# A change to a kernel

A Trainium2 kernel in raw Bass. Each change is traced through the code before it is run; then its result is given, and at the end why.

## The inputs

From the reference program:

~~~python
D_MODEL = 2048
BATCH = 1
SEQ = 256
DEPTH = 1
MEM_LEN = 256
GRID_W = 64
N_MIXERS = 4
GROUP_W = D_MODEL // N_MIXERS
ML_HEADS = 4
ML_DH = GROUP_W // ML_HEADS
ML_CHUNK = 64
ML_CONV = 3
HG_HEADS = 4
HG_DK = GROUP_W // HG_HEADS
HG_CHUNK = 16
FN_GROUPS = 4
FN_CH = GROUP_W // FN_GROUPS
NA_HEADS = 8
NA_DH = GROUP_W // NA_HEADS
NA_KH = 8
NA_KW = 16
XA_HEADS = 4
XA_DH = D_MODEL // XA_HEADS
MOE_GROUPS = 4
MOE_PER_GROUP = 8
MOE_EXPERTS = MOE_GROUPS * MOE_PER_GROUP
MOE_TOPK = 2
MOE_FF = D_MODEL // 4
MOE_BLOCK = 128
EPS = 1e-6
F32 = jnp.float32
IN_SIZES = (GROUP_W, GROUP_W, GROUP_W, GROUP_W, 4 * ML_HEADS,
            GROUP_W, GROUP_W, GROUP_W, GROUP_W, GROUP_W,
            GROUP_W,
            GROUP_W, GROUP_W, GROUP_W)
IN_W = 13 * GROUP_W + 4 * ML_HEADS
kernel_name = 'hybrid_parallel_heads_hmoe_encoder'
_drawn_inputs = setup_inputs
def setup_inputs(seed: int = 0) -> dict:
    key = jax.random.key(seed)
    ks = jax.random.split(key, 24)
    nrm = lambda k, shape, scale: jax.random.normal(k, shape, F32) * scale
    gain = lambda k, shape: 1.0 + 0.02 * jax.random.normal(k, shape, F32)
    gate_base = jnp.tile(jnp.concatenate([jnp.zeros((ML_HEADS,), F32), jnp.linspace(3.0, 6.0, ML_HEADS, dtype=F32)]), 2)
    dsc = D_MODEL ** -0.5
    return {
        'x': nrm(ks[0], (BATCH, SEQ, D_MODEL), 1.0),
        'mem': nrm(ks[1], (BATCH, MEM_LEN, D_MODEL), 1.0),
        'norm_mix': gain(ks[2], (DEPTH, D_MODEL)),
        'norm_cross': gain(ks[3], (DEPTH, D_MODEL)),
        'norm_ffn': gain(ks[4], (DEPTH, D_MODEL)),
        'norm_final': gain(ks[5], (D_MODEL,)),
        'norm_mem': gain(ks[6], (D_MODEL,)),
        'w_in': nrm(ks[7], (DEPTH, D_MODEL, IN_W), dsc),
        'mlstm_conv': nrm(ks[8], (DEPTH, ML_CONV, 2 * GROUP_W), ML_CONV ** -0.5),
        'mlstm_gate_bias': gate_base[None, :] + nrm(ks[9], (DEPTH, 4 * ML_HEADS), 0.1),
        'hgrn_lower_bound': nrm(ks[10], (DEPTH, GROUP_W), 0.1),
        'na_rpb': nrm(ks[11], (DEPTH, NA_HEADS, 2 * NA_KH - 1, 2 * NA_KW - 1), 0.05),
        'group_gain': gain(ks[12], (DEPTH, D_MODEL)),
        'w_out': nrm(ks[13], (DEPTH, D_MODEL, D_MODEL), dsc),
        'xa_wq': nrm(ks[14], (DEPTH, D_MODEL, D_MODEL), dsc),
        'xa_wk': nrm(ks[15], (DEPTH, D_MODEL, D_MODEL), dsc),
        'xa_wv': nrm(ks[16], (DEPTH, D_MODEL, D_MODEL), dsc),
        'xa_wo': nrm(ks[17], (DEPTH, D_MODEL, D_MODEL), dsc),
        'moe_router_group': nrm(ks[18], (DEPTH, D_MODEL, MOE_GROUPS), dsc),
        'moe_router_expert': nrm(ks[19], (DEPTH, D_MODEL, MOE_EXPERTS), dsc),
        'moe_w1': nrm(ks[20], (DEPTH, MOE_EXPERTS, D_MODEL, MOE_FF), dsc),
        'moe_w3': nrm(ks[21], (DEPTH, MOE_EXPERTS, D_MODEL, MOE_FF), dsc),
        'moe_w2': nrm(ks[22], (DEPTH, MOE_EXPERTS, MOE_FF, D_MODEL), MOE_FF ** -0.5),
    }
def setup_inputs(seed=0):
    import zlib
    import numpy as np
    out = dict(_drawn_inputs(seed))
    spreads = {}
    factors = {'norm_cross': 8.0, 'norm_final': 7.543, 'norm_mem': 8.0, 'na_rpb': 2.695, 'norm_ffn': 8.0}
    for name, (base, spread) in spreads.items():
        noise = np.random.default_rng([zlib.crc32(name.encode()), seed]).standard_normal(out[name].shape)
        drawn = base * np.exp(spread * noise) if base else spread * noise
        out[name] = jnp.asarray(drawn.astype(out[name].dtype))
    for name, factor in factors.items():
        out[name] = (out[name] * factor).astype(out[name].dtype)
    return out
~~~

## The kernel

This version passes the check below. Parts that the changes do not touch are left out, as marked.

~~~python
from contextlib import ExitStack
import numpy as np
import concourse.bass as bass
from concourse import mybir
ALU = mybir.AluOpType
ACT = mybir.ActivationFunctionType
AX = mybir.AxisListType
F32 = mybir.dt.float32
I32 = mybir.dt.int32
U32 = mybir.dt.uint32
U8 = mybir.dt.uint8
F32R = mybir.dt.float32r
P = 128
D = 2048
KT = D // P
T = 256
NT = T // P
GW = 512
NH = 4
CH = 4
NCH = KT // CH
RING_A = 4
FF = 512
# ... lines 24 to 34 stand in the diff
EPS = 1e-6
GRID_W = 64
# ... lines 37 to 84 left out
    before = (c[:, None] < c[None, :]) * 1.0
# ... lines 86 to 89 left out
class Arena:
    def __init__(self, tensor):
        self.t = tensor
    def __call__(self, kib, *shape, parts=P):
        a = int(round(kib * 256))
        n = int(np.prod(shape))
        v = self.t[0:parts, a:a + n]
        if len(shape) == 2:
            v = v.rearrange("p (a b) -> p a b", b=shape[1])
        if len(shape) == 3:
            v = v.rearrange("p (a b c) -> p a b c", b=shape[1], c=shape[2])
        if len(shape) == 4:
            v = v.rearrange("p (a b c d) -> p a b c d", b=shape[1], c=shape[2], d=shape[3])
        return v
def flat(v):
    if len(v.shape) == 3:
        return v.rearrange("p a b -> p (a b)")
    return v.rearrange("p a b c -> p (a b c)")
# ... lines 108 to 111 left out
def program(nc, ins, out, dbg=None):
    dbg = dbg or {}
    with ExitStack() as ctx:
        def sb(name, shape, dt=F32):
            return ctx.enter_context(nc.sbuf_tensor(name, shape, dt))
# ... lines 117 to 129 stand in the diff
        h = arena(0, NT, D)
        ring_a = [arena(16 + 8 * i, CH, 512) for i in range(RING_A)]
        w_lo = [at_r(f"w_lo{i}", 16 + 8 * i, [P, CH, 512]) for i in range(RING_A)]
        w_hi = [[at_r(f"w_hi{n}{i}", kib + 4 * i, [P, CH // 2, 512]) for i in range(4)] for n, kib in enumerate((0, 168))]
        split = {G_IN: (at_r("x_hi", 64, [P, KT, T]), at_r("x_lo", 48, [P, KT, T])),
                 G_WO: (at_r("y_hi", 136, [P, KT, T]), at_r("y_lo", 64, [P, KT, T])),
# ... lines 136 to 185 left out
        qT = arena(80, KT, T)
        xp = [arena(128 + 2 * i, NT, T) for i in range(XA_H)]
# ... lines 188 to 197 stand in the diff
        routec = arena(80, 2 * P + SLOTS + 1)
        before, ones, iota, iotap = (routec[:, 0:P], routec[:, P:2 * P], routec[:, 2 * P:2 * P + SLOTS],
                                     routec[:, 2 * P + SLOTS:])
# ... lines 201 to 209 left out
        hit0, hit1, hit, rank = small(NT, NE), small(NT, NE), small(NT, NE), small(3, NE)
        hits, n_first, n_over, st_first, st_over, st_gap, blocks, blk_in, rtmp = [small(NE) for _ in range(9)]
        ftmp = small(NT, 8)
# ... lines 213 to 222 stand in the diff
        def bank(b, *shape):
            w = int(np.prod(shape))
            vv = ps[:, b, 0:w]
            if len(shape) == 2:
                return vv.rearrange("p (a b) -> p a b", b=shape[1])
            if len(shape) == 3:
                return vv.rearrange("p (a b c) -> p a b c", b=shape[1], c=shape[2])
# ... lines 230 to 236 stand in the diff
                  "conv_dve", "silu_act", "gate_pe", "gate_dve", "gate_act", "ml_pe_s", "ml_pe_m", "ml_arg",
                  "ml_w", "ml_sw", "ml_pv", "ml_den", "ml_y", "fn_pe", "fn_act", "fn_dve",
                  "hp_act", "hp_dve", "h_sub", "h_exp", "h_mulq", "h_mulk", "h_pe", "h_cp", "h_o", "h_oev",
# ... lines 240 to 251 stand in the diff
        def split_chunk(g, i):
            return (g * NCH + i, w_hi[0]) if g < G_IN else ((g - G_WO + G_IN) * NCH + i, w_hi[1])
        def dense_chunk(g, i):
            if g < G_IN:
                w, c0 = ins["w_in"][0], W_IN[g][2]
            else:
                base = G_IN + 4 * ((g - G_IN) // 4)
                w, c0 = ins[w_src[base]][0], 512 * (g - base)
# ... lines 260 to 270 stand in the diff
            for n, name in enumerate(["norm_mix", "norm_cross", "norm_ffn", "norm_mem", "group_gain"]):
                src = ins[name] if name == "norm_mem" else ins[name][0]
# ... lines 273 to 278 stand in the diff
                    c = g * NCH + i
                    if c >= RING_A:
                        sp.wait_ge(S["chunk_used"], c - RING_A + 1)
                    sp.dma_start(ring_a[i], dense_chunk(g, i)).then_inc(s_ring[i], 16)
            for g in range(4):
                load_dense(g)
                if g == 0:
                    with nc.allow_non_contiguous_dma(reason="gate columns"):
                        sp.dma_start(wg, ins["w_in"][0][:, G_COL:G_COL + 16].rearrange("(c p) n -> p c n", p=P)).then_inc(S["wg_in"], 16)
                        sp.dma_start(gbias, ins["mlstm_gate_bias"][0].rearrange("(k h) -> h k", h=NH)).then_inc(S["gbias_in"], 16)
                    sp.dma_start(mixc, ins["c_mix"]).then_inc(S["cmix_in"], 16)
                    sp.dma_start(arena(188.25, 5 * 256), ins["c_dft"]).then_inc(S["cdft_in"], 16)
# ... lines 291 to 304 stand in the diff
                load_dense(g)
            sp.wait_ge(S["xs_o"], XA_H)
            with nc.allow_non_contiguous_dma(reason="router columns"):
# ... lines 308 to 338 stand in the diff
                sp.wait_ge(S["fin_dve"], j + 1)
                sp.dma_start(out[0, j * P:(j + 1) * P, :], res[:, j, :]).then_inc(S["out_done"], 16)
            sp.wait_ge(S["out_done"], 16 * NT)
        @block.gpsimd
        def _(pool):
# ... lines 344 to 355 left out
            for m in range(NA_H // 2 * NT):
# ... lines 357 to 363 left out
                for g in range(2):
                    r = 2 * j + 1 - g
                    for u in range(2):
# ... lines 367 to 369 left out
                        pool.dma_start(nbias[m % 2][g * 64:(g + 1) * 64, u, :].rearrange("p (a w) -> p a w", w=GRID_W),
                                       src).then_inc(S["bias_in0" if m % 2 == 0 else "bias_in1"], 16)
        @block.tensor
        def _(pe):
            mm = nc.tensor.matmul
            def turn(n, src, scales, part=range(KT // 2)):
                for kk in part:
# ... lines 377 to 379 left out
                    o_ = bank(4 + kk % 4, 2, NT, P)
# ... lines 381 to 385 left out
            def turn_split(n, src, scales, part=range(KT // 2)):
                for kk in part:
# ... lines 388 to 391 left out
                    o_ = bank(4 + kk % 4, 2, NT, P)
# ... lines 393 to 404 left out
            def dense_split(g, feature_major, act, part=range(NCH)):
                b0 = 2 * (g % 2)
                a_hi, a_lo = act
                for i in part:
# ... lines 409 to 412 left out
                    for c in range(CH):
# ... lines 414 to 417 left out
                        if feature_major:
                            for n in range(4):
                                o_ = ps[:, b0 + n // 2, (n % 2) * T:(n % 2 + 1) * T]
# ... lines 421 to 424 left out
                        else:
                            for j in range(NT):
                                o_, rows_ = ps[:, b0 + j, :], slice(j * P, (j + 1) * P)
# ... lines 428 to 482 left out
            def ml_values(hd):
                for w in range(2):
# ... lines 485 to 488 left out
                    o_ = bank(7 if w == 0 else 5, NT, P + 1)
                    parts = [(0, 0, 0, True, True), (1, 1, 0, True, False), (1, 2, 1, False, True)] if w == 0 else \
# ... lines 491 to 580 left out
            for m in range(NA_H // 2 * NT):
# ... lines 582 to 587 left out
                for u in range(2):
                    o_ = ps[:, 4 + 3 * u, 0:T]
# ... lines 590 to 667 left out
            pe.wait_ge(S["wr_in"], 32)
# ... lines 669 to 672 left out
            pe.wait_ge(S["route_in"], 16)
            pe.wait_ge(S["r_dve"], 3)
            o_ = bank(5, 3, NE)
            mm(o_[:, 0, :], before, hit[:, 0, :], start=True, stop=True)
            mm(o_[:, 1, :], before, hit[:, 1, :], start=True, stop=False)
            mm(o_[:, 1, :], ones, hit[:, 0, :], start=False, stop=True)
            mm(o_[:, 2, :], ones, hits, start=True, stop=True).then_inc(S["r_pe"], 1)
            pe.wait_ge(S["tab_dve"], 1)
            for k_ in range(KT):
# ... lines 682 to 688 stand in the diff
            pe.wait_ge(S["r_dve"], 4)
            mm(ps[0:1, 6, 0:P], eid, ident[:], start=True, stop=True)
            mm(ps[0:1, 6, P:2 * P], ost, ident[:], start=True, stop=True).then_inc(S["r_pe"], 1)
            pe.wait_ge(S["tab_dve"], 2)
            for s in range(SLOTS // P):
# ... lines 694 to 751 stand in the diff
            n = 0
            for s in range(SLOTS // P):
                for kk in range(4):
                    if n >= 4:
                        pe.wait_ge(S["c_act" if n % 2 == 0 else "c_dve"], (n - 4) // 2 + 2)
                    for u in range(4):
                        k_ = 4 * kk + u
                        last = mm(ps[:, 4 + n % 4, u * P:(u + 1) * P], ysT[:, k_, s * P:(s + 1) * P], ident[:], start=True, stop=True)
                    last.then_inc(S["c_tp"], 1)
# ... lines 761 to 773 left out
        def _(act):
# ... lines 775 to 784 left out
            def rsqrt(w):
# ... lines 786 to 788 left out
                fn(st[:, 24:24 + w], st[:, 16:16 + w], ACT.Exp, scale=-0.5).then_inc(S["rs_act"], 1)
# ... lines 790 to 803 left out
            def high(g, part):
                for i in part:
# ... lines 806 to 809 left out
                    for u in range(2):
                        fn(hi_ring[(2 * n + u) % 4][:], ring_a[i][:, 2 * u:2 * u + 2, :], ACT.Copy).then_inc(S["w_hi"], 1)
            def dense_out(g, dst, scale=1.0):
                act.wait_ge(S["chunk_used"], NCH * (g + 1))
                fn(dst, ps[:, 2 * (g % 2), :] if len(dst.shape) == 2 else bank(2 * (g % 2), NH, P), ACT.Copy, scale=scale).then_inc(S["proj_a"], 1)
            def w_in_out(g, name, fm, _, scale):
# ... lines 816 to 822 left out
                if g == 2:
                    act.wait_ge(S["conv_dve"], 1)
                    fn(flat(buf["q"]), flat(buf["q"]), ACT.Silu).then_inc(S["silu_act"], 1)
                    act.wait_ge(S["conv_dve"], 2)
                    fn(flat(buf["k"]), flat(buf["k"]), ACT.Silu).then_inc(S["silu_act"], 1)
# ... lines 828 to 906 left out
            fn(y[:, 0, GW:2 * GW], ps[:, 4, :], ACT.Copy).then_inc(S["h_oev"], 1)
            rsqrt(NT * NH)
            rsqrt(NT)
            for m in range(NA_H // 2 * NT):
# ... lines 911 to 919 left out
                fn(npt.rearrange("p u s t -> p (u s t)"), ps[:, 5, :], ACT.Copy).then_inc(S["na_tev"], 1)
# ... lines 921 to 946 left out
            def xa_turned(hd):
                act.wait_ge(S["xs_t"], hd + 1)
                fn(flat(xpt[hd]), ps[:, 4 + hd, :], ACT.Copy).then_inc(S["xs_tev"], 1)
            def xa_out_hi(hd):
                b0 = 2 * (hd % 2)
                act.wait_ge(S["xs_o"], hd + 1)
                fn(split[G_XO][0][:, 4 * hd:4 * hd + 4, :].rearrange("p c t -> p (c t)"), flat(ps[:, b0:b0 + 2, :]), ACT.Copy).then_inc(S["xs_oa"], 1)
# ... lines 954 to 975 left out
            turned(1, xT, 2, part=range(6, 8))
# ... lines 977 to 979 left out
            for j in range(NT):
# ... lines 981 to 1043 stand in the diff
            for s in range(SLOTS // P):
                for kk in range(4):
                    if n % 2 == 0:
                        act.wait_ge(S["c_tp"], n + 2)
                        fn(ys[:, s, kk * 512:(kk + 1) * 512], ps[:, 4 + n % 4, :], ACT.Copy).then_inc(S["c_act"], 1)
                    n += 1
            for j in range(NT):
                act.wait_ge(S["c_add"], 4 * (j + 1))
                fn(arena(104, D), h[:, j, :], ACT.Square, accum_out=st[:, 0:1]).then_inc(S["sq_act"], 1)
                rsqrt(1)
        @block.vector
        def _(dve):
# ... lines 1056 to 1061 left out
            def rsqrt(w, inv):
                calls[0] += 1
                ss, var, r, t_ = st[:, 0:w], st[:, 8:8 + w], st[:, 24:24 + w], st[:, 32:32 + w]
                V.tensor_scalar(var, ss, inv, EPS, ALU.mult, ALU.add).then_inc(S["var_dve"], 1)
# ... lines 1066 to 1096 left out
            def low(g, part):
                for i in part:
                    n, hi_ring = split_chunk(g, i)
                    for u in range(2):
                        dve.wait_ge(S["w_hi"], 2 * n + u + 1)
                        V.tensor_tensor(w_lo[i][:, 2 * u:2 * u + 2, :], ring_a[i][:, 2 * u:2 * u + 2, :],
                                        hi_ring[(2 * n + u) % 4][:].bitcast(F32), ALU.subtract).then_inc(S["w_lo"], 1)
            def dense_out(g, dst, scale=1.0):
                dve.wait_ge(S["chunk_used"], NCH * (g + 1))
                src = ps[:, 2 * (g % 2) + 1, :] if len(dst.shape) == 2 else bank(2 * (g % 2) + 1, NH, P)
                (V.tensor_copy(dst, src) if scale == 1.0 else V.tensor_scalar(dst, src, scale, None, ALU.mult)).then_inc(S["proj_b"], 1)
            def dense_add(g, n):
                dve.wait_ge(S["chunk_used"], NCH * (g + 1))
                for j in range(NT):
                    hv = h[:, j, GW * n:GW * (n + 1)]
                    V.tensor_tensor(hv, ps[:, 2 * (g % 2) + j, :], hv, ALU.add).then_inc(S["proj_a" if j == 0 else "proj_b"], 1)
# ... lines 1113 to 1121 left out
            def w_in_out(g, name, fm, _, scale):
# ... lines 1123 to 1132 left out
                if g == 1:
                    dve.wait_ge(S["proj_a"], 2)
                    dve.wait_ge(S["proj_b"], 2)
                    for n, (raw, dst) in enumerate((("mq", "q"), ("mk", "k"))):
# ... lines 1137 to 1140 left out
                        for c in range(NH):
                            o_, i_ = buf[dst][:, c, 1:T], buf[raw][:, c, 0:T - 1]
                            last = V.scalar_tensor_tensor(o_, i_, tap(0, c), o_, ALU.mult, ALU.add)
                        step(last)
                        for c in range(NH):
                            o_, i_ = buf[dst][:, c, 0:T - 1], buf[raw][:, c, 1:T]
# ... lines 1147 to 1157 left out
                if g == 5:
# ... lines 1159 to 1162 left out
                    V.tensor_tensor_scan(gb[:, 0, :], gone[0:NH, :], lf[:, 0, :], 0.0, ALU.mult, ALU.add)
                    step(V.tensor_tensor_scan(gb[:, 1, ::-1], gone[0:NH, :], lf[:, 1, ::-1], 0.0, ALU.mult, ALU.add))
                    step(V.tensor_tensor(gr[:, 0:2, :], gt[:, 0::2, :], gb, ALU.subtract))
                    V.tensor_tensor_scan(gm[:, 0, :], gr[:, 0, :], gr[:, 0, :], 0.0, ALU.max, ALU.max)
                    step(V.tensor_tensor_scan(gm[:, 1, ::-1], gr[:, 1, ::-1], gr[:, 1, ::-1], 0.0, ALU.max, ALU.max))
# ... lines 1168 to 1173 stand in the diff
            dve.wait_ge(S["ts_pe"], 8)
            row_scale()
            den, rden = st[:, 44:48].rearrange("p (w j) -> p w j", w=2), st[:, 48:52].rearrange("p (w j) -> p w j", w=2)
            def ml_weights(hd):
                dve.wait_ge(S["ml_pe_m"], hd + 1)
                for w in range(2):
                    if hd >= 1:
                        dve.wait_ge(S["ml_w"], 2 * hd - 1 + w)
                    V.tensor_tensor(marg[w].rearrange("p (j t) -> p j t", j=NT), bank(6, 2, NT, P)[:, w], bc_mid(tri[w], NT),
                                    ALU.add).then_inc(S["ml_arg"], 1)
# ... lines 1184 to 1222 left out
            V.tensor_copy(fa[:, 1].rearrange("p g c n -> p (g c n)"), flat(ps[:, 6:8, :])).then_inc(S["fn_dve"], 1)
# ... lines 1224 to 1232 left out
            for w, name in enumerate(("hff", "hfb")):
# ... lines 1234 to 1236 left out
                V.tensor_tensor(flat(htmp), flat(he[w]), f, ALU.subtract).then_inc(S["hp_dve"], 1)
                for c in range(NH):
                    o_, i_ = hb[w][:, c, :], he[w][:, c, :]
                    if w == 1:
                        o_, i_ = o_[:, ::-1], i_[:, ::-1]
# ... lines 1242 to 1244 left out
            V.tensor_tensor(flat(hqk[1]), flat(buf["hff"]), flat(buf["hfb"]), ALU.add).then_inc(S["hp_dve"], 1)
# ... lines 1246 to 1274 left out
            def scores(s):
# ... lines 1276 to 1279 left out
                if lev == HG_LEVELS - 1:
                    o_ = decay_to[:, w, :, P:2 * P] if w == 0 else decay_to[:, w, :, 0:P]
# ... lines 1282 to 1402 left out
            dve.wait_ge(S["route_in"], 16)
# ... lines 1404 to 1435 left out
            V.tensor_tensor(vdif, fmax8[:, :, 1], fmax8[:, :, 0], ALU.subtract).then_inc(S["r_dve"], 1)
# ... lines 1437 to 1443 left out
            V.tensor_tensor(hits, hit[:, 0, :], hit[:, 1, :], ALU.add).then_inc(S["r_dve"], 1)
# ... lines 1445 to 1471 left out
            def selection(sel, scale0, scale1):
                for j in range(NT):
                    V.tensor_scalar(sel[:, j, :], iota, slot0[:, j:j + 1], scale0[:, j:j + 1], ALU.is_equal, ALU.mult)
                    step(V.tensor_scalar(sel_t, iota, slot1[:, j:j + 1], scale1[:, j:j + 1], ALU.is_equal, ALU.mult))
                    last = V.tensor_tensor(sel[:, j, :], sel[:, j, :], sel_t, ALU.add)
                    if j < NT - 1:
                        step(last)
# ... lines 1479 to 1486 stand in the diff
                step(V.tensor_tensor(blocks, blocks, rtmp, ALU.add))
            step(V.tensor_tensor_scan(blk_in, one32, blocks, 0.0, ALU.mult, ALU.add))
            step(V.tensor_scalar(rtmp, blk_in, iotap, None, ALU.is_le))
            step(V.tensor_reduce(eid, rtmp, AX.X, ALU.add))
            step(V.tensor_scalar(eid, eid, float(NE - 1), None, ALU.min))
# ... lines 1492 to 1497 left out
            V.tensor_scalar(ost, ost, float(SLOTS), None, ALU.min).then_inc(S["r_dve"], 1)
# ... lines 1499 to 1503 left out
            V.memset(xsT[:, :, SLOTS:], 0.0).then_inc(S["g_dve"], 1)
            dve.wait_ge(S["r_pe"], 3)
            V.tensor_copy(table[0:1, 0:NE], st_first[0:1, :])
            V.tensor_copy(table[0:1, 32:64], ps[0:1, 6, 0:32])
            V.tensor_copy(table[0:1, 64:96], ps[0:1, 6, P:P + 32])
            V.tensor_copy(table[0:1, 96:97], blk_in[0:1, NE - 1:NE]).then_inc(S["tab_dve"], 1)
# ... lines 1510 to 1570 stand in the diff
            for s in range(SLOTS // P):
                for kk in range(4):
                    if n % 2 == 1:
                        dve.wait_ge(S["c_tp"], n + 2)
                        V.tensor_copy(ys[:, s, kk * 512:(kk + 1) * 512], ps[:, 4 + n % 4, :]).then_inc(S["c_dve"], 1)
                    n += 1
            for j in range(NT):
                for g in range(4):
# ... lines 1579 to 1581 left out
                    V.tensor_tensor(hv, ps[:, m % 4, :], hv, ALU.add).then_inc(S["c_add"], 1)
# ... lines 1583 to 1585 left out
                dve.wait_ge(S["fgain_in"], 16)
# ... lines 1587 to 1607 left out
~~~

## The check

Each version is built for the chip and then run in the instruction-level simulator with its race detector on. The run must end, and the outputs must be finite and agree with the reference within bounds. A version can fail by a data race, a semaphore race, a deadlock, NaN or inf, wrong values, a read of memory that it has not written, or a refusal by the build. The simulator fills memory that was never written with NaN and refuses most reads of bytes that still belong to an earlier tile.

## Change 1, to the kernel above

~~~diff
--- before.py
+++ after.py
@@ -24,11 +24,9 @@
 NE = 32
 NG = 4
 PG = NE // NG
-UCH = 8
-DCH = 4
-RING_E = 4
+ECH = 4
+RING_E = 3 * ECH
 EB = 64
-EW = 96
 OVK = -(-(T - EB) // EB)
 OVB = 2 * T // EB
 SLOTS = 2 * T
@@ -117,13 +115,15 @@
         def sem(name):
             return ctx.enter_context(nc.semaphore(name))
         base = -(-nc.sbuf_base // 32) * 32
-        arena = Arena(sb("arena", [P, 200 * 256]))
+        arena = Arena(sb("arena", [P, 202 * 256]))
         def at_r(name, kib, shape):
             return nc.alloc_sbuf_tensor_at(name, shape, F32R, offset=base + int(kib * 1024))
         ident = sb("ident", [P, P])
         cols = sb("cols", [P, 104])
         table = sb("table", [1, 128], I32)
         diag = sb("diag", [P, NT, P])
+        stack = sb("stack", [P, EB])
+        ffn_gain = sb("ffn_gain", [P, KT])
         st = sb("stats", [P, 64])
         hmask = sb("hmask", [P, 2 * (HG_LEVELS - 1) * P], U8).rearrange("p (d l t) -> p d l t", d=2, t=P)
         ps = ctx.enter_context(nc.psum_tensor("ps", [P, 8, 512], F32))
@@ -188,10 +188,12 @@
         xpt = [arena(192 + 2 * i, NT, T) for i in range(XA_H)]
         xsT = arena(16, KT, SLOTS + EB)
         ysT = arena(52, KT, SLOTS + EB)
-        xe_hi, xe_lo = at_r("xe_hi", 88, [P, KT, EB]), at_r("xe_lo", 92, [P, KT, EB])
+        xe = arena(88, KT, EB)
+        up_ev = arena(92, 2, FF)
         selgT = arena(96, SLOTS // P, T)
-        hT = arena(100, FF // P, EW)
-        sg = arena(102, FF, parts=EB)
+        hT = arena(100, ECH, EB)
+        dn_ev = [arena(101, 512), arena(200, 512)]
+        sg = arena(103, ECH, EB)
         sel_r, sel_g, sel_t = arena(64, NT, SLOTS), arena(68, NT, SLOTS), arena(78, SLOTS)
         wr = arena(101, KT, 36)
         rt = arena(72, 1024)
@@ -213,10 +215,9 @@
         egrp, gsum, ggate, vdif, w0, w1, e0, e1, slot0, slot1, negm, goh = [small(NT) for _ in range(12)]
         goh4 = small(NT, 4)
         eid, ost, gexp = small(1), small(1), small(4)
-        ring_up = [arena(136 + 8 * i, CH, 512) for i in range(RING_E)]
-        up_lo = [at_r(f"up_lo{i}", 136 + 8 * i, [P, CH, 512]) for i in range(RING_E)]
-        up_hi = [at_r(f"up_hi{i}", 104 + 8 * i, [P, CH, 512]) for i in range(RING_E)]
-        ring_dn = [arena(168 + 8 * i, CH, 512) for i in range(RING_E)]
+        ring_kib = [104, 112, 120, 128, 152, 160, 184, 192, 136, 144, 168, 176]
+        ring_up = [[arena(ring_kib[ECH * m + i], ECH, FF) for i in range(ECH)] for m in range(2)]
+        ring_dn = [arena(ring_kib[2 * ECH + i], D) for i in range(ECH)]
         ys = arena(16, SLOTS // P, D)
         fgain = arena(136, D)
         res = arena(144, NT, D)
@@ -230,7 +231,7 @@
             return vv
         S = {}
         for n in ["x_in", "mem_in", "eye_in", "rows_in", "cmix_in", "cdft_in", "cmask_in", "wg_in", "gbias_in",
-                  "bias_in0", "bias_in1", "route_in", "wr_in", "fgain_in", "out_done",
+                  "bias_in0", "bias_in1", "route_in", "wr_in", "fgain_in", "ffn_in", "out_done",
                   "chunk_used", "proj_a", "proj_b", "act_step", "dve_step", "pool_step",
                   "sq_act", "var_dve", "rs_act", "diag_dve", "tp_pe", "tp_act", "tp_dve", "ts_pe", "ts_hi", "ts_lo",
                   "w_hi", "w_lo", "cols_pe", "cols_act",
@@ -240,12 +241,13 @@
                   "na_s", "na_m", "na_max", "na_p", "na_r", "na_t", "na_tev", "na_o", "na_y", "y_done",
                   "xs_pe", "xs_max", "xs_p", "xs_diag", "xs_t", "xs_tev", "xs_o", "xs_oa", "xs_od",
                   "r_pe", "r_dve", "r_act", "g_pe", "g_act", "g_dve", "sg_pe", "sg_act", "tab_dve",
-                  "xe_hi", "xe_lo", "up_hi", "up_lo", "up_used", "dn_used", "e_sg", "e_h", "e_turn", "e_hT", "e_ya", "e_yd",
+                  "stack_dve", "xe_dve", "up_used0", "up_used1", "dn_used", "ev_g", "ev_u", "sum_g", "sum_u", "e_sg", "e_h",
+                  "ev_a", "ev_d", "ty_a", "ty_d", "e_ya", "e_yd",
                   "c_tp", "c_act", "c_dve", "c_pe", "c_add", "fin_dve"]:
             S[n] = sem(n)
         s_ring = [sem(f"ring_a{i}") for i in range(RING_A)]
-        s_up = [sem(f"ring_up{i}") for i in range(RING_E)]
-        s_dn = [sem(f"ring_dn{i}") for i in range(RING_E)]
+        s_up = [[sem(f"ring_up{m}_{i}") for i in range(ECH)] for m in range(2)]
+        s_dn = [sem(f"ring_dn{i}") for i in range(ECH)]
         block = ctx.enter_context(nc.Block())
         w_src = {G_WK: "xa_wk", G_WV: "xa_wv", G_WO: "w_out", G_WQ: "xa_wq", G_XO: "xa_wo"}
         g1, g3, g2 = ins["moe_w1"][0], ins["moe_w3"][0], ins["moe_w2"][0]
@@ -260,11 +262,10 @@
             return w[i * CH * P:(i + 1) * CH * P, c0:c0 + 512].rearrange("(c p) n -> p c n", p=P)
         def of_expert(w, e):
             return w[e] if isinstance(e, int) else w[bass.ds(e, 1)].rearrange("a k n -> (a k) n")
-        def up_chunk(e, i):
-            w, q = of_expert((g1, g3)[i // 4], e), i % 4
-            return w[q * CH * P:(q + 1) * CH * P, :].rearrange("(c p) n -> p c n", p=P)
+        def up_chunk(e, m, i):
+            return of_expert((g1, g3)[m], e).rearrange("(p k) n -> p k n", k=KT)[:, ECH * i:ECH * (i + 1), :]
         def down_chunk(e, i):
-            return of_expert(g2, e)[:, i * 512:(i + 1) * 512].rearrange("(c p) n -> p c n", p=P)
+            return of_expert(g2, e).rearrange("(p c) d -> p c d", c=ECH)[:, i, :]
         @block.sync
         def _(sp):
             sp.dma_start(ident[:], ins["c_eye"]).then_inc(S["eye_in"], 16)
@@ -273,6 +274,7 @@
                 sp.dma_start(rows[n * KT:(n + 1) * KT, :], src.rearrange("(k p) -> k p", p=P)).then_inc(S["rows_in"], 16)
             sp.dma_start(rows[80:104, :], ins["mlstm_conv"][0].rearrange("t (c p) -> (t c) p", p=P)).then_inc(S["rows_in"], 16)
             sp.dma_start(h, ins["x"][0].rearrange("(j p) d -> p j d", p=P)).then_inc(S["x_in"], 16)
+            sp.dma_start(ffn_gain[:], ins["norm_ffn"][0].rearrange("(p k) -> p k", k=KT)).then_inc(S["ffn_in"], 16)
             sp.dma_start(mem, ins["mem"][0].rearrange("(j p) d -> p j d", p=P)).then_inc(S["mem_in"], 16)
             def load_dense(g):
                 for i in range(NCH):
@@ -291,14 +293,20 @@
                     sp.dma_start(hmask_f, ins["c_masks"]).then_inc(S["cmask_in"], 16)
             for g in range(4, G_WO):
                 load_dense(g)
-            def load_up(e, n, i):
-                if not (isinstance(n, int) and n == 0 and i < RING_E):
-                    sp.wait_ge(S["up_used"], n * UCH + (i + 1 - RING_E))
-                sp.dma_start(ring_up[i % RING_E], up_chunk(e, i)).then_inc(s_up[i % RING_E], 16)
+            def load_up(e, n, m, i):
+                if not (isinstance(n, int) and n == 0):
+                    sp.wait_ge(S["up_used0" if m == 0 else "up_used1"], n * ECH + (i + 1 - ECH))
+                sp.dma_start(ring_up[m][i], up_chunk(e, m, i)).then_inc(s_up[m][i], 16)
             def load_down(e, n, i):
                 if not (isinstance(n, int) and n == 0):
-                    sp.wait_ge(S["dn_used"], n * DCH + (i + 1 - RING_E))
+                    sp.wait_ge(S["dn_used"], n * ECH + (i + 1 - ECH))
                 sp.dma_start(ring_dn[i], down_chunk(e, i)).then_inc(s_dn[i], 16)
+            def load_expert(e, n):
+                for m in range(2):
+                    for i in range(ECH):
+                        load_up(e, n, m, i)
+                for i in range(ECH):
+                    load_down(e, n, i)
             sp.wait_ge(S["chunk_used"], G_IN * NCH)
             sp.dma_start(h, ins["x"][0].rearrange("(j p) d -> p j d", p=P)).then_inc(S["x_in"], 16)
             for g in range(G_WO, G_XO + 4):
@@ -308,31 +316,20 @@
                 sp.dma_start(wr[:, :, 0:NG], ins["moe_router_group"][0].rearrange("(c p) n -> p c n", p=P)).then_inc(S["wr_in"], 16)
                 sp.dma_start(wr[:, :, NG:], ins["moe_router_expert"][0].rearrange("(c p) n -> p c n", p=P)).then_inc(S["wr_in"], 16)
             sp.dma_start(routec, ins["c_route"]).then_inc(S["route_in"], 16)
+            for m in range(2):
+                for i in range(ECH):
+                    load_up(0, 0, m, i)
             sp.wait_ge(S["chunk_used"], (G_XO + 4) * NCH)
-            for i in range(RING_E):
-                load_up(0, 0, i)
-            for i in range(DCH):
+            for i in range(ECH):
                 load_down(0, 0, i)
-            for i in range(RING_E, UCH):
-                load_up(0, 0, i)
-            for i in range(UCH):
-                load_up(1, 1, i)
-            with sp.Fori(2, NE) as e:
-                for i in range(UCH):
-                    load_up(e, e, i)
-                    if i % 2 == 1:
-                        load_down(e - 1, e - 1, i // 2)
-            for i in range(DCH):
-                load_down(NE - 1, NE - 1, i)
+            with sp.Fori(1, NE) as e:
+                load_expert(e, e)
             sp.wait_ge(S["tab_dve"], 3)
             nov = sp.value_load(table[0:1, 96:97], min_val=0, max_val=OVB)
             with sp.Fori(0, OVB) as b:
                 with sp.If(b < nov):
                     e = sp.value_load(table[0:1, bass.ds(b + 32, 1)], min_val=0, max_val=NE - 1)
-                    for i in range(UCH):
-                        load_up(e, b + NE, i)
-                    for i in range(DCH):
-                        load_down(e, b + NE, i)
+                    load_expert(e, b + NE)
             sp.wait_ge(S["c_tp"], 1)
             sp.dma_start(fgain, ins["norm_final"].rearrange("(a d) -> a d", a=1).to_broadcast([P, D])).then_inc(S["fgain_in"], 16)
             for j in range(NT):
@@ -682,7 +679,7 @@
                 if k_ >= 4:
                     pe.wait_ge(S["g_act" if k_ % 2 == 0 else "g_dve"], (k_ - 4) // 2 + 1)
                 for j in range(NT):
-                    last = mm(ps[:, 4 + k_ % 4, :], h[:, j, k_ * P:(k_ + 1) * P], sel_r[:, j, :], start=(j == 0), stop=(j == NT - 1))
+                    last = mm(ps[:, 4 + k_ % 4, :], h[:, j, k_::KT], sel_r[:, j, :], start=(j == 0), stop=(j == NT - 1))
                 last.then_inc(S["g_pe"], 1)
             pe.wait_ge(S["g_act"], KT // 2)
             pe.wait_ge(S["g_dve"], KT // 2 + 1)
@@ -694,58 +691,80 @@
                 for j in range(NT):
                     last = mm(bank(4 + s // 2, 2, NT, P)[:, s % 2, j, :], sel_g[:, j, s * P:(s + 1) * P], ident[:], start=True, stop=True)
             last.then_inc(S["sg_pe"], 1)
-            def up(n, i):
-                r = i % RING_E
+            def up(n, m, i):
                 if i == 0:
-                    pe.wait_ge(S["xe_lo"], n + 1)
-                pe.wait_ge(S["up_lo"], n * UCH + (i + 1))
-                for c in range(CH):
-                    k_ = (i % 4) * CH + c
-                    o_ = ps[0:EB, i // 4, :]
-                    mm(o_, xe_hi[:, k_, :], up_hi[r][:, c, :], start=(k_ == 0), stop=False)
-                    mm(o_, xe_hi[:, k_, :], up_lo[r][:, c, :], start=False, stop=False)
-                    last = mm(o_, xe_lo[:, k_, :], up_hi[r][:, c, :], start=False, stop=(k_ == KT - 1))
-                last.then_inc(S["up_used"], 1)
-            def turn_h(n):
-                pe.wait_ge(S["e_h"], n + 1)
-                for f in range(FF // P):
-                    last = mm(bank(6, FF // P, P)[:, f, :], sg[:, f * P:(f + 1) * P], ident[0:EB, :], start=True, stop=True)
-                last.then_inc(S["e_turn"], 1)
+                    if m == 0:
+                        pe.wait_ge(S["xe_dve"], n + 1)
+                    if not (isinstance(n, int) and n == 0):
+                        pe.wait_ge(S["ev_g" if m == 0 else "ev_u"], n)
+                pe.wait_ge(s_up[m][i], (n + 1) * 16)
+                for c in range(ECH):
+                    rows_ = slice(EB * (c % 2), EB * (c % 2 + 1))
+                    last = mm(ps[rows_, m, :], xe[:, ECH * i + c, :], ring_up[m][i][:, c, :],
+                              start=(i == 0 and c < 2), stop=(i == ECH - 1 and c >= 2))
+                last.then_inc(S["up_used0" if m == 0 else "up_used1"], 1)
+            def sums(n):
+                if not (isinstance(n, int) and n == 0):
+                    pe.wait_ge(S["e_h"], n)
+                for m in range(2):
+                    pe.wait_ge(S["ev_g" if m == 0 else "ev_u"], n + 1)
+                    for c in range(ECH):
+                        last = mm(bank(2 + m, ECH, EB)[:, c, :], up_ev[:, m, c::ECH], stack[:], start=True, stop=True)
+                    last.then_inc(S["sum_g" if m == 0 else "sum_u"], 1)
             def down(n, i):
                 if i == 0:
-                    pe.wait_ge(S["e_hT"], n + 1)
-                if not (isinstance(n, int) and n == 0):
-                    pe.wait_ge(S["e_ya" if i < 2 else "e_yd"], n * 2 + (i % 2 - 1))
+                    pe.wait_ge(S["e_h"], n + 1)
+                    if not (isinstance(n, int) and n == 0):
+                        pe.wait_ge(S["ev_a"], n)
+                        pe.wait_ge(S["ev_d"], n)
                 pe.wait_ge(s_dn[i], (n + 1) * 16)
-                for c in range(CH):
-                    for f in range(FF // P):
-                        last = mm(bank(2 + i, CH, EW)[:, c, :], ring_dn[i][:, f, c * P:(c + 1) * P],
-                                  hT[:, f, :], start=(f == 0), stop=(f == FF // P - 1))
+                for b in range(4):
+                    last = mm(ps[EB * (b % 2):EB * (b % 2 + 1), 4 + b // 2, :], hT[:, i, :], ring_dn[i][:, b * 512:(b + 1) * 512],
+                              start=(i == 0), stop=(i == ECH - 1))
                 last.then_inc(S["dn_used"], 1)
+            def turn_y(n):
+                for u in range(2):
+                    pe.wait_ge(S["ev_a" if u == 0 else "ev_d"], n + 1)
+                    if not (isinstance(n, int) and n == 0):
+                        pe.wait_ge(S["e_ya" if u == 0 else "e_yd"], n)
+                    for c in range(4):
+                        last = mm(bank(6 + u, 4, P)[:, c, :], dn_ev[u][:, c * P:(c + 1) * P], ident[:], start=True, stop=True)
+                    last.then_inc(S["ty_a" if u == 0 else "ty_d"], 1)
             def block_n(n, back):
+                up(n, 0, 0)
+                up(n, 0, 1)
                 if back is not None:
-                    turn_h(back)
-                for i in range(UCH):
-                    up(n, i)
-                    if back is not None and i % 2 == 1:
-                        down(back, i // 2)
+                    sums(back)
+                up(n, 0, 2)
+                up(n, 0, 3)
+                if back is not None:
+                    for i in range(ECH):
+                        down(back, i)
+                up(n, 1, 0)
+                up(n, 1, 1)
+                if back is not None:
+                    turn_y(back)
+                up(n, 1, 2)
+                up(n, 1, 3)
+            def finish_n(n):
+                sums(n)
+                for i in range(ECH):
+                    down(n, i)
+                turn_y(n)
             pe.wait_ge(S["sg_act"], 1)
+            pe.wait_ge(S["stack_dve"], 1)
             pe.wait_ge(S["proj_b"], G_XO + 4)
             block_n(0, None)
             block_n(1, 0)
             with pe.Fori(2, NE) as e:
                 block_n(e, e - 1)
-            turn_h(NE - 1)
-            for i in range(DCH):
-                down(NE - 1, i)
+            finish_n(NE - 1)
             pe.wait_ge(S["tab_dve"], 3)
             nov = pe.value_load(table[0:1, 96:97], min_val=0, max_val=OVB)
             with pe.Fori(0, OVB) as b:
                 with pe.If(b < nov):
                     block_n(b + NE, None)
-                    turn_h(b + NE)
-                    for i in range(DCH):
-                        down(b + NE, i)
+                    finish_n(b + NE)
             nc.tensor.matmul(ps[:, 6, 0:P], ident[:], ident[:], start=True, stop=True).then_inc(S["c_tp"], 1)
             pe.wait_ge(S["c_act"], 1)
             pe.wait_ge(S["c_dve"], 1)
@@ -981,63 +1000,62 @@
                 step(fn(gexp, logit[:, j, 0:NG], ACT.Exp, bias=negm[:, j:j + 1], accum_out=gsum[:, j:j + 1]))
             act.wait_ge(S["r_dve"], 2)
             fn(vdif, vdif, ACT.Exp).then_inc(S["r_act"], 1)
+            act.wait_ge(S["ffn_in"], 16)
             for k in range(0, KT, 2):
                 act.wait_ge(S["g_pe"], k + 1)
-                fn(xsT[:, k, 0:SLOTS], ps[:, 4 + k % 4, :], ACT.Copy, scale=cols[:, 2 * KT + k:2 * KT + k + 1]).then_inc(S["g_act"], 1)
+                fn(xsT[:, k, 0:SLOTS], ps[:, 4 + k % 4, :], ACT.Copy, scale=ffn_gain[:, k:k + 1]).then_inc(S["g_act"], 1)
             act.wait_ge(S["sg_pe"], 1)
             fn(flat(selgT), flat(ps[:, 4:6, :]), ACT.Copy).then_inc(S["sg_act"], 1)
             act.wait_ge(S["sg_act"], 1)
             def start_of(n):
                 at = n if isinstance(n, int) else bass.ds(n, 1)
                 return act.value_load(table[0:1, at:at + 1] if isinstance(n, int) else table[0:1, at], min_val=0, max_val=SLOTS)
-            def tokens_hi(n, s):
+            def up_out(n, m):
+                act.wait_ge(S["up_used0" if m == 0 else "up_used1"], n * ECH + ECH)
                 if not (isinstance(n, int) and n == 0):
-                    act.wait_ge(S["up_used"], n * UCH)
-                fn(xe_hi[:], xsT[:, :, bass.ds(s, EB)], ACT.Copy).then_inc(S["xe_hi"], 1)
-            def weights_hi(n, part):
-                for i in part:
-                    r = i % RING_E
-                    act.wait_ge(s_up[r], n * 32 + 16 * (i // RING_E + 1))
-                    fn(up_hi[r][:], ring_up[r], ACT.Copy).then_inc(S["up_hi"], 1)
+                    act.wait_ge(S["sum_g" if m == 0 else "sum_u"], n)
+                fn(up_ev[:, m, :], ps[:, m, :], ACT.Copy).then_inc(S["ev_g" if m == 0 else "ev_u"], 1)
             def silu(n):
-                act.wait_ge(S["up_used"], n * UCH + 4)
+                act.wait_ge(S["sum_g"], n + 1)
                 if not (isinstance(n, int) and n == 0):
-                    act.wait_ge(S["e_turn"], n)
-                fn(sg, ps[0:EB, 0, :], ACT.Silu).then_inc(S["e_sg"], 1)
-            def output(n, s, i):
-                act.wait_ge(S["dn_used"], n * DCH + (i + 1))
+                    act.wait_ge(S["e_h"], n)
+                fn(flat(sg), flat(bank(2, ECH, EB)), ACT.Silu).then_inc(S["e_sg"], 1)
+            def down_out(n):
+                act.wait_ge(S["dn_used"], n * ECH + ECH)
                 if not (isinstance(n, int) and n == 0):
-                    act.wait_ge(S["e_ya"], n * 2 + (i - 1))
-                fn(ysT[:, CH * i:CH * (i + 1), bass.ds(s, EB)], bank(2 + i, CH, EW)[:, :, 0:EB], ACT.Copy).then_inc(S["e_ya"], 1)
+                    act.wait_ge(S["ty_a"], n)
+                fn(dn_ev[0], ps[:, 4, :], ACT.Copy).then_inc(S["ev_a"], 1)
+            def output(n, s):
+                act.wait_ge(S["ty_a"], n + 1)
+                if not (isinstance(n, int) and n == 0):
+                    act.wait_ge(S["e_ya"], n)
+                fn(ysT[:, 0:8, bass.ds(s, EB)].rearrange("p (b c) t -> p b c t", b=2),
+                   ps[:, 6, :].rearrange("p (c b t) -> p b c t", c=4, b=2), ACT.Copy).then_inc(S["e_ya"], 1)
             def block_n(n, back):
-                weights_hi(n, range(0, 1))
-                tokens_hi(n, start_of(n))
-                weights_hi(n, range(1, 4))
                 if back is not None:
-                    sb_ = start_of(back)
-                    output(back, sb_, 0)
-                weights_hi(n, range(4, 6))
+                    s_back = start_of(back)
+                    silu(back)
+                up_out(n, 0)
+                if back is not None:
+                    down_out(back)
+                    output(back, s_back)
+                up_out(n, 1)
+            def finish_n(n, s):
                 silu(n)
-                if back is not None:
-                    output(back, sb_, 1)
-                weights_hi(n, range(6, UCH))
+                down_out(n)
+                output(n, s)
             act.wait_ge(S["tab_dve"], 3)
             block_n(0, None)
             block_n(1, 0)
             with act.Fori(2, NE) as e:
                 block_n(e, e - 1)
-            for i in range(2):
-                output(NE - 1, start_of(NE - 1), i)
+            finish_n(NE - 1, start_of(NE - 1))
             nov = act.value_load(table[0:1, 96:97], min_val=0, max_val=OVB)
             with act.Fori(0, OVB) as b:
                 with act.If(b < nov):
                     s = start_of(b + 64)
-                    tokens_hi(b + NE, s)
-                    weights_hi(b + NE, range(0, 6))
-                    silu(b + NE)
-                    weights_hi(b + NE, range(6, UCH))
-                    for i in range(2):
-                        output(b + NE, s, i)
+                    block_n(b + NE, None)
+                    finish_n(b + NE, s)
             act.wait_ge(S["c_tp"], 1)
             fn(st[:, 60:61], ident[:, 0:1], ACT.Copy).then_inc(S["c_act"], 1)
             n = 0
@@ -1168,6 +1186,7 @@
                     step(V.tensor_tensor(gr[:, 2:4, :], gb, gm, ALU.add))
                     V.tensor_scalar(gm, gm, -1.0, None, ALU.mult).then_inc(S["gate_dve"], 1)
             dve.wait_ge(S["eye_in"], 16)
+            V.tensor_tensor(stack[:], ident[:, 0:EB], ident[:, EB:2 * EB], ALU.add).then_inc(S["stack_dve"], 1)
             row_scale()
             dve.wait_ge(S["cols_act"], 1)
             turned_lo(0, split[G_IN][1], split[G_IN][0], 0)
@@ -1479,8 +1498,9 @@
                 last.then_inc(S["tab_dve"], 1)
             def gathered(k):
                 dve.wait_ge(S["g_pe"], k + 1)
-                V.tensor_scalar(xsT[:, k, 0:SLOTS], ps[:, 4 + k % 4, :], cols[:, 2 * KT + k:2 * KT + k + 1], None, ALU.mult).then_inc(S["g_dve"], 1)
+                V.tensor_scalar(xsT[:, k, 0:SLOTS], ps[:, 4 + k % 4, :], ffn_gain[:, k:k + 1], None, ALU.mult).then_inc(S["g_dve"], 1)
             selection(sel_r, st[:, 40:42], st[:, 40:42])
+            dve.wait_ge(S["ffn_in"], 16)
             step(V.tensor_scalar(blocks, n_over, 0.0, None, ALU.is_gt))
             for k in range(1, OVK):
                 step(V.tensor_scalar(rtmp, n_over, float(k * EB), None, ALU.is_gt))
@@ -1510,61 +1530,48 @@
             def start_of(n):
                 at = n if isinstance(n, int) else bass.ds(n, 1)
                 return dve.value_load(table[0:1, at:at + 1] if isinstance(n, int) else table[0:1, at], min_val=0, max_val=SLOTS)
-            def tokens_lo(n, s):
-                dve.wait_ge(S["xe_hi"], n + 1)
-                V.tensor_tensor(xe_lo[:], xsT[:, :, bass.ds(s, EB)], xe_hi[:].bitcast(F32), ALU.subtract).then_inc(S["xe_lo"], 1)
-            def weights_lo(n, part):
-                for i in part:
-                    r = i % RING_E
-                    dve.wait_ge(S["up_hi"], n * UCH + (i + 1))
-                    V.tensor_tensor(up_lo[r][:], ring_up[r], up_hi[r][:].bitcast(F32), ALU.subtract).then_inc(S["up_lo"], 1)
+            def tokens(n, s):
+                if not (isinstance(n, int) and n == 0):
+                    dve.wait_ge(S["up_used1"], n * ECH)
+                V.tensor_copy(xe, xsT[:, :, bass.ds(s, EB)]).then_inc(S["xe_dve"], 1)
             def gating(n):
-                dve.wait_ge(S["up_used"], n * UCH + UCH)
+                dve.wait_ge(S["sum_u"], n + 1)
                 dve.wait_ge(S["e_sg"], n + 1)
-                V.tensor_tensor(sg, ps[0:EB, 1, :], sg, ALU.mult).then_inc(S["e_h"], 1)
-            def hidden(n):
-                dve.wait_ge(S["e_turn"], n + 1)
-                V.tensor_copy(hT, bank(6, FF // P, P)[:, :, 0:EW]).then_inc(S["e_hT"], 1)
-            def outputs(n, s):
-                for i in (2, 3):
-                    dve.wait_ge(S["dn_used"], n * DCH + (i + 1))
-                    V.tensor_copy(ysT[:, CH * i:CH * (i + 1), bass.ds(s, EB)], bank(2 + i, CH, EW)[:, :, 0:EB]).then_inc(S["e_yd"], 1)
-            def block_n(n, back, back2):
-                weights_lo(n, range(0, 1))
+                if not (isinstance(n, int) and n == 0):
+                    dve.wait_ge(S["dn_used"], n * ECH)
+                V.tensor_tensor(flat(hT), flat(bank(3, ECH, EB)), flat(sg), ALU.mult).then_inc(S["e_h"], 1)
+            def down_out(n):
+                dve.wait_ge(S["dn_used"], n * ECH + ECH)
+                if not (isinstance(n, int) and n == 0):
+                    dve.wait_ge(S["ty_d"], n)
+                V.tensor_copy(dn_ev[1], ps[:, 5, :]).then_inc(S["ev_d"], 1)
+            def output(n, s):
+                dve.wait_ge(S["ty_d"], n + 1)
+                if not (isinstance(n, int) and n == 0):
+                    dve.wait_ge(S["e_yd"], n)
+                V.tensor_copy(ysT[:, 8:16, bass.ds(s, EB)].rearrange("p (b c) t -> p b c t", b=2),
+                              ps[:, 7, :].rearrange("p (c b t) -> p b c t", c=4, b=2)).then_inc(S["e_yd"], 1)
+            def finish_n(n, s):
+                gating(n)
+                down_out(n)
+                output(n, s)
+            def block_n(n, back):
+                tokens(n, start_of(n))
                 if back is not None:
-                    gating(back)
-                tokens_lo(n, start_of(n))
-                weights_lo(n, range(1, 2))
-                if back is not None:
-                    hidden(back)
-                weights_lo(n, range(2, 3))
-                if back2 is not None:
-                    outputs(back2, start_of(back2))
-                weights_lo(n, range(3, 5))
-                if back2 is not None:
-                    dve.wait_ge(S["e_yd"], n * 2 - 2)
-                weights_lo(n, range(5, UCH))
+                    finish_n(back, start_of(back))
             dve.wait_ge(S["tab_dve"], 3)
-            block_n(0, None, None)
-            block_n(1, 0, None)
+            block_n(0, None)
+            block_n(1, 0)
             with dve.Fori(2, NE) as e:
-                block_n(e, e - 1, e - 2)
-            gating(NE - 1)
-            hidden(NE - 1)
-            outputs(NE - 2, start_of(NE - 2))
-            dve.wait_ge(S["e_yd"], 2 * NE - 2)
-            outputs(NE - 1, start_of(NE - 1))
+                block_n(e, e - 1)
+            finish_n(NE - 1, start_of(NE - 1))
             nov = dve.value_load(table[0:1, 96:97], min_val=0, max_val=OVB)
             with dve.Fori(0, OVB) as b:
                 with dve.If(b < nov):
                     n = b + NE
                     s = start_of(b + 64)
-                    tokens_lo(n, s)
-                    weights_lo(n, range(UCH))
-                    gating(n)
-                    hidden(n)
-                    dve.wait_ge(S["e_yd"], n * 2)
-                    outputs(n, s)
+                    tokens(n, s)
+                    finish_n(n, s)
             dve.wait_ge(S["c_tp"], 1)
             V.tensor_copy(st[:, 61:62], ident[:, 0:1]).then_inc(S["c_dve"], 1)
             n = 0
~~~

### Trace

1. The diff, in order.
 - Constants: `ECH = 4`, `RING_E = 12`. `EW` is gone.
 - Arena grows 200 to 202 KiB. New `stack` and `ffn_gain`.
 - Buffers: `xe` 88–92 KiB, `up_ev` 92–96, `hT` 100–101, `dn_ev` at 101–103 and 200–202, `sg` 103–104.
 - Rings: gate at 104–136, up at 152–168 and 184–200, down at 136–152 and 168–184.
 - Semaphores: one per ring slot, plus `up_used0/1`, `ev_*`, `sum_*`, `ty_*`, `stack_dve`, `xe_dve`, `ffn_in`.
 - SP: `ffn_gain` load, expert 0's up chunks moved ahead of the `chunk_used` wait, `load_expert` loop.
 - PE: `k_::KT` gather; `up` banks 0–1, `sums` banks 2–3, `down` banks 4–5, `turn_y` banks 6–7.
 - ACT: `up_out`, `silu`, `down_out`, `output`.
 - DVE: `stack`, gains, `tokens`, `gating`, `down_out`, `output`.

2. Space. In bytes: arena 206848, ident 512, cols 416, table 512, diag 1024, stack 256, ffn_gain 64, stats 256, together 209888. `hmask` adds 256·(HG_LEVELS−1), and HG_LEVELS is left out, as is `nc.sbuf_base`. The Trainium skill gives about 208 KiB usable, 212992. That leaves 3104 for `hmask` and base, so up to twelve mask levels fit with base 0. The total cannot be closed exactly, but nothing printed exceeds it.

3. Layout of the mathematics. The gather takes `h[:, j, k_::KT]`, so partition p of chunk k holds feature 16p+k. The gain is `"(p k) -> p k"`, and the weight is `"(p k) n -> p k n"`. All three agree. `sums` uses `up_ev[:, m, c::ECH]`, so partition q of c is hidden unit 4q+c. The down weight `"(p c) d -> p c d"` matches. `stack` is the identity's two halves added, so output token t adds rows t and 64+t, the even and odd c partial sums. Consistent.

4. Accumulation flags. In `up`, c even writes partitions 0–63 and c odd 64–127 of bank m, with start on `i == 0 and c < 2`. Does the second start erase the first group? The Trainium skill says a first matmul clears bits only over the quadrants it writes; 0–1 and 2–3 are disjoint. `down` repeats this with b even and odd. Four `sums` groups in one bank each start and stop alone. No damage here.

5. Output mapping. `turn_y` transposes column block c of `dn_ev[u]`; bank 6+u holds (c, b, t) with widths 4, 2, 64. Feature block is 4b+c, and `"p (b c) t -> p b c t"` with b=2 targets exactly this, k 0–7 for u=0 and 8–15 for u=1. Shapes agree.

6. SP waits. For n=1, i=0, `load_up` waits `up_used0 >= 1`, the first use of slot 0. For n=31, i=3 it waits 124, all uses through expert 30. `load_down` is the same. PE waits `(n+1)*16` on a per-slot semaphore, and a second DMA on a slot cannot start until its user finished. Counts are exact.

7. Early prefetch. Do loads at 128–136 and 192–200 hit `xp` and `xpt`? `sp.wait_ge(S["xs_o"], XA_H)` stands before them and the attention matmuls have finished by then. `w_hi[1]` at 168–184 is avoided. Where `xT` and the other split of `G_XO` lie is in omitted lines; nothing is concluded about them.

8. First reads on DVE. `tokens(0)` reads `xsT`, half of it written by ACT. DVE has passed `dve.wait_ge(S["r_pe"], 3)`; PE issued that increment after `pe.wait_ge(S["g_act"], KT // 2)`. Thus ACT's half is ordered. `stack` is waited on through `stack_dve`, and `ffn_gain` through `ffn_in` on both readers.

9. Steady trip n=5. PE: two ups, `sums(4)` on `e_h >= 4` and `ev_* >= 5`, two ups, `down(4)` on `e_h >= 5`, two more, `turn_y(4)` on `ev_a, ev_d >= 5` and `e_ya, e_yd >= 4`, and the last two ups. ACT: `silu(4)`, `up_out(5,0)`, `down_out(4)`, `output(4)`, `up_out(5,1)`. DVE: `tokens(5)` on `up_used1 >= 20`, then gating, evacuation, output. Each wait names an event earlier in this order, so no cycle appears. Banks 6 and 7 are protected between trips by the `e_ya`/`e_yd` waits at the next `turn_y`.

10. Last trip. `finish_n(31)` on PE ends with `turn_y(31)`: bank 6, increment `ty_a` to 32, then bank 7 after `ev_d >= 32` and `e_yd >= 31`. ACT then does `act.wait_ge(S["ty_a"], 32)` and reads `ps[:, 6, :]`, incrementing `e_ya` to 32. Who next writes bank 6 with no overflow blocks? PE waits only `tab_dve >= 3`, already met, and loads `nov`, then issues the unchanged line `nc.tensor.matmul(ps[:, 6, 0:P], ident[:], ident[:], ...).then_inc(S["c_tp"], 1)`.

11. Is there a wait between? `e_ya >= 32` is waited on by PE only in a later `turn_y`, which is absent, and `pe.wait_ge(S["c_act"], 1)` comes after the dummy matmul. ACT waits `c_tp` after its read, which orders nothing before it. With overflow blocks the final `finish_n` leaves the same hole one trip later. In the old code bank 6 held `turn_h`, whose reader's `e_hT` was awaited by `down(n, 0)`; that wait left with the removed block. DVE's `ev_d` does not depend on ACT's `output(31)` either. So the write and the read of bank 6 are unordered on every path. The Trainium skill calls a TensorE write meeting a ScalarE read in one bank and quadrant a collision. Bank 7 is not touched by the dummy, and the later combine use of banks comes after `c_act` and `c_dve`.

12. Weighing. The steady-state protocol, layouts and DMA reuse hold on the printed lines. Unprinted residents under the early prefetch remain a lesser doubt, also of the race kind. The certain fault is the closing dummy matmul into bank 6 against ACT's last `output`. A race detector should report it, whatever the timing; overwritten output values would be only its consequence. The forecast is a data race.

Verdict before the run: it fails with a data race (chance of passing: 5 in 100).

### Result

The version failed with a data race.

~~~text
PsumBankConflict: PSUM bank conflict (core 0): PE WRITE(ps) and the earlier Activation READ(ps) both use PSUM bank 6, partitions 0-31, and nothing orders them: the earlier instruction is Activation instruction #596 and engine PE is only synchronized with Activation instructions through #595.
Prior Instruction I-7259 : ACT Activation out=[dt.float32@arena_set:R[Activation_tmp_7257][[51712, 128], [576, 8], [1, 64]]] in=[dt.float32@ps_set+3072:[[4096, 128], [64, 2], [128, 4], [1, 64]], 0, 1, 0] func=ActivationFunctionType.Copy  update:S[e_ya]++1
Current Instruction I-6179 :  PE Matmult out=[dt.float32@ps_set+3072:[[4096, 128], [1, 128]]] in=[dt.float32@ident_set:[[128, 128], [1, 128]], dt.float32@ident_set:[[128, 128], [1, 128]]] start_tensor_calc=True stop_tensor_calc=True tile_size=(128, 128) tile_position=(0, 0)  update:S[c_tp]++1
~~~

## Trying a fix

Step 11 found this fault. The message's earlier access, Activation #596 with `S[e_ya]++1`, is the last `output` reading bank 6. Its PE write with `S[c_tp]++1` is the dummy matmul, while PE is synchronized only through #595. Bank 0's last reader is already awaited through `ev_g`.

~~~diff
--- before.py
+++ after.py
@@ -766,5 +766,5 @@
                     block_n(b + NE, None)
                     finish_n(b + NE)
-            nc.tensor.matmul(ps[:, 6, 0:P], ident[:], ident[:], start=True, stop=True).then_inc(S["c_tp"], 1)
+            nc.tensor.matmul(ps[:, 0, 0:P], ident[:], ident[:], start=True, stop=True).then_inc(S["c_tp"], 1)
             pe.wait_ge(S["c_act"], 1)
             pe.wait_ge(S["c_dve"], 1)
~~~

The last `sums(n)` waits `ev_g >= n + 1`, so ACT's last read of bank 0 precedes the dummy matmul, with or without overflow blocks. No count or space changes, and the dummy result is unused. Banks 4 to 7 are rewritten only after `c_act` and `c_dve`. The remaining risk is a fault in the combine tail or in the values, which the first run did not reach. A pass is likely. Chance of passing: 87 in 100.

The patched version passed the check.

The run confirms that the dummy in bank 0 passes with the combine tail and the values, though the patched version was not run on a chip. The patch cures the fault: the wait on `ev_g` in the last `sums` orders ACT's read of bank 0 before the dummy. It gives up nothing of the change. Bank 1 would serve too, through `ev_u`, as would a wait on `e_ya` at the end of `finish_n`.

## Why change 1 failed

The rule comes from the message, and the Trainium skill's PSUM page agrees: a TensorE write meeting a ScalarE read in one bank and quadrant raises `PSUM_COLLISION` and can corrupt the read. Before the change, `down` awaited bank 6's reader. A run on the chip could return that error or wrong data whenever the two overlap, and an early dummy would overwrite columns 0–127 (not run).

The trace in hindsight. The forecast was right. Steps 10 and 11 decided it, and both hold. The byte total 209888 recounts, as do the semaphore values 124, 20 and 32.

Step 8 rests partly on left-out lines, because not every increment of `r_pe` is printed. Step 10's "already met" for `tab_dve` is a fair inference. Step 2's open space total is settled by the build, which gave a program. Step 7's doubt about the early prefetch is met by the patched version, which keeps those lines and passed the simulator; that says nothing about the chip.

To carry over. When a change reassigns PSUM banks, check unchanged instructions after the loop that write a fixed bank, such as a dummy matmul used only for its semaphore. Find the wait by which TensorE learns that the bank's last reader in the final trip has finished.
